# Point at which the Vector engine evacuates the transposed forget-gate column in the projection phase of a hand-synchronised hybrid attention and expert block

A Trainium2 kernel in raw Bass, reviewed for correctness before it was run.

## The reference

~~~python
import math
import jax
import jax.numpy as jnp
from jax import lax
import numpy as np
D_MODEL = 1024
BATCH = 1
SEQ = 256
DEPTH = 1
HEAD_DIM = D_MODEL // 16
N_FOX_HEADS = 8
N_MOBA_HEADS = 8
FOX_WIDTH = N_FOX_HEADS * HEAD_DIM
MOBA_WIDTH = N_MOBA_HEADS * HEAD_DIM
IN_COLS = 3 * FOX_WIDTH + N_FOX_HEADS + 3 * MOBA_WIDTH + 2 * D_MODEL
Q_BLOCK = 128
MOBA_BLOCK = 256
MOBA_TOPK = 3
MOBA_Q_CHUNK = 32
PEER_HEADS = 8
PEER_N_KEYS = 128
PEER_N_EXPERTS = PEER_N_KEYS * PEER_N_KEYS
PEER_TOPK = 16
PEER_QUERY_DIM = 256
PEER_HALF = PEER_QUERY_DIM // 2
PEER_TOKEN_CHUNK = 128
EPS = 1e-6
NEG = -1e30
kernel_name = "hybrid_fox_moba_peer_adaln_block"
def rms_norm(x, g):
    xf = x.astype(jnp.float32)
    y = xf * lax.rsqrt(jnp.mean(xf * xf, axis=-1, keepdims=True) + EPS)
    return (y * g.astype(jnp.float32)).astype(x.dtype)
def fox_attention(q, k, v, log_f):
    B, H, S, d = q.shape
    F = jnp.cumsum(log_f, axis=-1)
    nq = S // Q_BLOCK
    qb = q.reshape(B, H, nq, Q_BLOCK, d).transpose(2, 0, 1, 3, 4)
    Fq = F.reshape(B, H, nq, Q_BLOCK).transpose(2, 0, 1, 3)
    kpos = jnp.arange(S)
    scale = d ** -0.5
    def block(args):
        qi, Fi, i = args
        s = jnp.einsum('bhqd,bhkd->bhqk', qi, k).astype(jnp.float32) * scale
        s = s + Fi[..., None] - F[:, :, None, :]
        qpos = i * Q_BLOCK + jnp.arange(Q_BLOCK)
        s = jnp.where(kpos[None, :] <= qpos[:, None], s, NEG)
        p = jax.nn.softmax(s, axis=-1).astype(v.dtype)
        return jnp.einsum('bhqk,bhkd->bhqd', p, v)
    out = lax.map(block, (qb, Fq, jnp.arange(nq)))
    return out.transpose(1, 2, 0, 3, 4).reshape(B, H, S, d)
def moba_attention(q, k, v, slopes):
    B, H, S, d = q.shape
    nb = -(-S // MOBA_BLOCK)
    s_pad = nb * MOBA_BLOCK
    pad = ((0, 0), (0, 0), (0, s_pad - S), (0, 0))
    qp, kp, vp = jnp.pad(q, pad), jnp.pad(k, pad), jnp.pad(v, pad)
    kb = kp.reshape(B, H, nb, MOBA_BLOCK, d)
    vb = vp.reshape(B, H, nb, MOBA_BLOCK, d)
    k_mean = jnp.mean(kb.astype(jnp.float32), axis=3)
    n_sel = min(MOBA_TOPK, nb - 1)
    C = MOBA_Q_CHUNK
    nc = s_pad // C
    qc = qp.reshape(B, H, nc, C, d).transpose(2, 0, 1, 3, 4)
    scale = d ** -0.5
    offs = jnp.arange(MOBA_BLOCK)
    b_idx = jnp.arange(B)[:, None, None, None]
    h_idx = jnp.arange(H)[None, :, None, None]
    slope4 = slopes.astype(jnp.float32)[None, :, None, None]
    slope5 = slope4[..., None]
    def chunk(args):
        qi, ci = args
        t0 = ci * C
        bt = t0 // MOBA_BLOCK
        qpos = t0 + jnp.arange(C)
        k_own = lax.dynamic_index_in_dim(kb, bt, axis=2, keepdims=False)
        v_own = lax.dynamic_index_in_dim(vb, bt, axis=2, keepdims=False)
        own_pos = bt * MOBA_BLOCK + offs
        dist_own = (qpos[:, None] - own_pos[None, :]).astype(jnp.float32)
        s_own = jnp.einsum('bhqd,bhkd->bhqk', qi, k_own).astype(jnp.float32) * scale - slope4 * dist_own
        s_own = jnp.where(dist_own >= 0, s_own, NEG)
        if n_sel == 0:
            p = jax.nn.softmax(s_own, axis=-1).astype(v.dtype)
            return jnp.einsum('bhqk,bhkd->bhqd', p, v_own)
        gate = jnp.einsum('bhqd,bhnd->bhqn', qi.astype(jnp.float32), k_mean)
        gate = jnp.where(jnp.arange(nb) < bt, gate, NEG)
        _, sel = lax.top_k(gate, n_sel)
        k_g = kb[b_idx, h_idx, sel]
        v_g = vb[b_idx, h_idx, sel]
        sel_pos = sel[..., None] * MOBA_BLOCK + offs
        dist_sel = (qpos[None, None, :, None, None] - sel_pos).astype(jnp.float32)
        s_sel = jnp.einsum('bhqd,bhqnkd->bhqnk', qi, k_g).astype(jnp.float32) * scale - slope5 * dist_sel
        s_sel = jnp.where((sel < bt)[..., None], s_sel, NEG)
        logits = jnp.concatenate([s_sel.reshape(B, H, C, n_sel * MOBA_BLOCK), s_own], axis=-1)
        p = jax.nn.softmax(logits, axis=-1).astype(v.dtype)
        p_sel = p[..., :n_sel * MOBA_BLOCK].reshape(B, H, C, n_sel, MOBA_BLOCK)
        p_own = p[..., n_sel * MOBA_BLOCK:]
        return (jnp.einsum('bhqnk,bhqnkd->bhqd', p_sel, v_g)
                + jnp.einsum('bhqk,bhkd->bhqd', p_own, v_own))
    out = lax.map(chunk, (qc, jnp.arange(nc)))
    return out.transpose(1, 2, 0, 3, 4).reshape(B, H, s_pad, d)[:, :, :S]
def peer_ffn(h, w_q, sub_keys, u_tab, v_tab):
    B, S, D = h.shape
    T = B * S
    ht = h.reshape(T, D)
    q = (ht @ w_q).reshape(T, PEER_HEADS, 2, PEER_HALF)
    sc = jnp.einsum('thpc,hpnc->thpn', q, sub_keys).astype(jnp.float32)
    s1, i1 = lax.top_k(sc[:, :, 0], PEER_TOPK)
    s2, i2 = lax.top_k(sc[:, :, 1], PEER_TOPK)
    cand = (s1[..., :, None] + s2[..., None, :]).reshape(T, PEER_HEADS, PEER_TOPK * PEER_TOPK)
    cand_id = (i1[..., :, None] * PEER_N_KEYS + i2[..., None, :]).reshape(T, PEER_HEADS, PEER_TOPK * PEER_TOPK)
    top_s, pos = lax.top_k(cand, PEER_TOPK)
    eid = jnp.take_along_axis(cand_id, pos, axis=-1)
    g = jax.nn.softmax(top_s, axis=-1).astype(h.dtype)
    nc = T // PEER_TOKEN_CHUNK
    def chunk(args):
        hc, ec, gc = args
        a = jnp.einsum('cd,chkd->chk', hc, u_tab[ec])
        w = gc * jax.nn.gelu(a)
        return jnp.einsum('chk,chkd->cd', w, v_tab[ec])
    y = lax.map(chunk, (ht.reshape(nc, PEER_TOKEN_CHUNK, D),
                        eid.reshape(nc, PEER_TOKEN_CHUNK, PEER_HEADS, PEER_TOPK),
                        g.reshape(nc, PEER_TOKEN_CHUNK, PEER_HEADS, PEER_TOPK)))
    return y.reshape(B, S, D)
def setup_inputs(seed: int = 0) -> dict:
    key = jax.random.key(seed)
    ks = jax.random.split(key, 20)
    D = D_MODEL
    nrm = lambda k, shape, s: jax.random.normal(k, shape, jnp.float32) * s
    return {
        "x": nrm(ks[0], (BATCH, SEQ, D), 1.0),
        "c": nrm(ks[1], (BATCH, D), 1.0),
        "w_ada": nrm(ks[2], (DEPTH, D, 6 * D), D ** -0.5),
        "b_ada": nrm(ks[3], (DEPTH, 6 * D), 0.02),
        "norm1_g": 1.0 + nrm(ks[4], (DEPTH, D), 0.05),
        "w_in": nrm(ks[5], (DEPTH, D, IN_COLS), D ** -0.5),
        "b_fgate": jnp.linspace(1.0, 4.0, N_FOX_HEADS, dtype=jnp.float32)[None, :] + nrm(ks[6], (DEPTH, N_FOX_HEADS), 0.1),
        "fox_q_g": 1.0 + nrm(ks[7], (DEPTH, HEAD_DIM), 0.05),
        "fox_k_g": 1.0 + nrm(ks[8], (DEPTH, HEAD_DIM), 0.05),
        "moba_q_g": 1.0 + nrm(ks[9], (DEPTH, HEAD_DIM), 0.05),
        "moba_k_g": 1.0 + nrm(ks[10], (DEPTH, HEAD_DIM), 0.05),
        "w_up_fox": nrm(ks[11], (DEPTH, FOX_WIDTH, D), FOX_WIDTH ** -0.5),
        "w_up_moba": nrm(ks[12], (DEPTH, MOBA_WIDTH, D), MOBA_WIDTH ** -0.5),
        "w_out": nrm(ks[13], (DEPTH, D, D), D ** -0.5),
        "norm2_g": 1.0 + nrm(ks[14], (DEPTH, D), 0.05),
        "w_peer_q": nrm(ks[15], (DEPTH, D, PEER_HEADS * PEER_QUERY_DIM), D ** -0.5),
        "peer_sub_keys": nrm(ks[16], (DEPTH, PEER_HEADS, 2, PEER_N_KEYS, PEER_HALF), PEER_HALF ** -0.5),
        "peer_u": nrm(ks[17], (DEPTH, PEER_N_EXPERTS, D), D ** -0.5),
        "peer_v": nrm(ks[18], (DEPTH, PEER_N_EXPERTS, D), (PEER_HEADS * PEER_TOPK) ** -0.5),
    }
def reference(x, c, w_ada, b_ada, norm1_g, w_in, b_fgate, fox_q_g, fox_k_g, moba_q_g, moba_k_g,
              w_up_fox, w_up_moba, w_out, norm2_g, w_peer_q, peer_sub_keys, peer_u, peer_v):
    B, S, D = x.shape
    slopes = 2.0 ** (-8.0 * jnp.arange(1, N_MOBA_HEADS + 1, dtype=jnp.float32) / N_MOBA_HEADS)
    split_at = list(np.cumsum([FOX_WIDTH, FOX_WIDTH, FOX_WIDTH, N_FOX_HEADS,
                               MOBA_WIDTH, MOBA_WIDTH, MOBA_WIDTH, D_MODEL]))
    def heads(t, n_h):
        return t.reshape(B, S, n_h, HEAD_DIM).transpose(0, 2, 1, 3)
    def merge_heads(t):
        return t.transpose(0, 2, 1, 3).reshape(B, S, -1)
    silu_c = jax.nn.silu(c)
    for l in range(DEPTH):
        mod = (silu_c @ w_ada[l] + b_ada[l])[:, None, :]
        shift1, scale1, gate1, shift2, scale2, gate2 = jnp.split(mod, 6, axis=-1)
        h = rms_norm(x, norm1_g[l]) * (1.0 + scale1) + shift1
        z = h @ w_in[l]
        q_a, k_a, v_a, f_a, q_b, k_b, v_b, g_a, g_b = jnp.split(z, split_at, axis=-1)
        q_a = rms_norm(heads(q_a, N_FOX_HEADS), fox_q_g[l])
        k_a = rms_norm(heads(k_a, N_FOX_HEADS), fox_k_g[l])
        log_f = jax.nn.log_sigmoid((f_a + b_fgate[l]).astype(jnp.float32)).transpose(0, 2, 1)
        y_a = merge_heads(fox_attention(q_a, k_a, heads(v_a, N_FOX_HEADS), log_f))
        q_b = rms_norm(heads(q_b, N_MOBA_HEADS), moba_q_g[l])
        k_b = rms_norm(heads(k_b, N_MOBA_HEADS), moba_k_g[l])
        y_b = merge_heads(moba_attention(q_b, k_b, heads(v_b, N_MOBA_HEADS), slopes))
        mixed = jax.nn.sigmoid(g_a) * (y_a @ w_up_fox[l]) + jax.nn.sigmoid(g_b) * (y_b @ w_up_moba[l])
        x = x + gate1 * (mixed @ w_out[l])
        h2 = rms_norm(x, norm2_g[l]) * (1.0 + scale2) + shift2
        x = x + gate2 * peer_ffn(h2, w_peer_q[l], peer_sub_keys[l], peer_u[l], peer_v[l])
    return x
_drawn_inputs = setup_inputs
def setup_inputs(seed=0):
    import zlib
    import numpy as np
    out = dict(_drawn_inputs(seed))
    spreads = {}
    factors = {'b_ada': 3.555,
     'norm1_g': 3.81,
     'fox_q_g': 8.0,
     'fox_k_g': 8.0,
     'moba_q_g': 8.0,
     'moba_k_g': 8.0,
     'norm2_g': 7.963}
    for name, (base, spread) in spreads.items():
        noise = np.random.default_rng([zlib.crc32(name.encode()), seed]).standard_normal(out[name].shape)
        drawn = base * np.exp(spread * noise) if base else spread * noise
        out[name] = jnp.asarray(drawn.astype(out[name].dtype))
    for name, factor in factors.items():
        out[name] = (out[name] * factor).astype(out[name].dtype)
    return out
~~~

## The kernel before

This version deadlocked:

~~~text
DeadlockException: Deadlock detected!
simulate(): machine quiescent with 37 timeline(s) still parked — deadlock:
  core 0 I-1237: parked on SemWait { wait: SyncWait { sync_type: semaphore, id: 111, ant_name: Some("psum_item_ready"), wait_mode: sem_ge_imm, wait_value: Some(27), wait_reg: None }, receive_overhead_ns: 7 }
  core 0 I-1239: parked on DeviceAcquire { device: Engine { engine: DVE, component: WAIT_STAGE }, role: OTHER, parts: DeviceParts { mask: 65535, mode: 0 } }
  core 0 I-1241: parked on DeviceAcquire { device: Engine { engine: DVE, component: WAIT_STAGE }, role: OTHER, parts: DeviceParts { mask: 65535, mode: 0 } }
  core 0 I-1243: parked on DeviceAcquire { device: Engine { engine: DVE, component: WAIT_STAGE }, role: OTHER, parts: DeviceParts { mask: 65535, mode: 0 } }
  core 0 I-1245: parked on DeviceAcquire { device: Engine { engine: DVE, component: WAIT_STAGE }, role: OTHER, parts: DeviceParts { mask: 65535, mode: 0 } }
  core 0 I-1247: parked on DeviceAcquire { device: Engine { engine: DVE, component: WAIT_STAGE }, role: OTHER, parts: DeviceParts { mask: 65535, mode: 0 } }
  core 0 I-1249: parked on DeviceAcquire { device: Engine { engine: DVE, component: WAIT_STAGE }, role: OTHER, parts: DeviceParts { mask: 65535, mode: 0 } }
  core 0 I-1251: parked on DeviceAcquire { device: Engine { engine: DVE, component: WAIT_STAGE }, role: OTHER, parts: DeviceParts { mask: 65535, mode: 0 } }
[cut]
~~~

Parts that the change does not touch are left out, as marked.

~~~python
from contextlib import ExitStack
import concourse.bass as bass
from concourse import mybir
F32 = mybir.dt.float32
U32 = mybir.dt.uint32
I32 = mybir.dt.int32
ALU = mybir.AluOpType
ACT = mybir.ActivationFunctionType
AX_X = mybir.AxisListType.X
P = 128
EPS = 1e-6
NEG = -1e30
HD = 64
HEADS = 8
TOPK = 16
LISTS = 2 * HEADS
WIDE = 4
NARROW = 4
NCAND = WIDE * TOPK + (TOPK - WIDE) * NARROW
NW = 4
NL = 2
NU = 8
NV = 8
ND = 8
NB = 6
NS = 4
QA, KA, VA, QB, KB, VB = range(6)
NZ = 10
ADA = 12
ADA_FIRST = 4
# ... lines 31 to 53 left out
def z_order(tiles):
    items = ["f"]
    late = []
    for c in range(NZ):
        items += [("z", c, t) for t in range(tiles)]
        items += late
        late = [("qkT", c, t) for t in range(tiles)] if c in (QA, KA, QB, KB) else []
        if c == VA:
            items.append("Fcol")
    return items + late
def block_kernel(nc, x, c, w_ada, b_ada, norm1_g, w_in, b_fgate, fox_q_g, fox_k_g, moba_q_g, moba_k_g,
                 w_up_fox, w_up_moba, w_out, norm2_g, w_peer_q, peer_sub_keys, peer_u, peer_v, out):
    T, D = x.shape[1], x.shape[2]
    TILES = T // P
    KD = D // P
    HALF = D // 2
    NG = TILES * HEADS
    GW = HEADS * HD
    F_AT = 3 * GW
# ... lines 73 to 82 left out
    with ExitStack() as ctx:
        def sb(name, shape, dt=F32):
            return ctx.enter_context(nc.sbuf_tensor(name, shape, dt))
        def sem(name):
            return ctx.enter_context(nc.semaphore(name))
# ... lines 88 to 147 left out
        banks = [ctx.enter_context(nc.psum_tensor(f"bank{b}", [P, 512], F32)) for b in range(NB)]
        ps_y = ctx.enter_context(nc.psum_tensor("ps_y", [P, D], F32))
# ... lines 150 to 165 left out
        s_fexp = sem("exp_f_ready")
        s_fone = sem("one_plus_exp_ready")
        s_fln = sem("log_ready")
        s_F = sem("F_ready")
        s_mod = sem("modulation_ready")
        s_dg = sem("column_diagonal_ready")
        s_sc_max = sem("score_max_ready")
        s_exp = sem("exp_ready")
        s_prob = sem("prob_ready")
        s_x1 = sem("x1_ready")
        s_g0 = sem("top_scores_shifted")
        s_g1 = sem("top_scores_exp")
        s_eid = sem("expert_ids_ready")
        s_idx = sem("idx_ready")
        s_free = sem("row_slot_seen_free")
        s_u = [sem(f"u_landed{n}") for n in range(NU)]
        s_v = [sem(f"v_landed{n}") for n in range(NV)]
        s_ufree = sem("u_slots_free")
        s_vfree = sem("v_slots_free")
        s_gelu = sem("gelu_ready")
        s_ew = sem("expert_weights_ready")
        s_diag = sem("diag_ready")
        s_ytaken = sem("y_read")
        s_yrow = sem("y_row_ready")
        s_stored = sem("stored")
        def bank(key):
            return banks[plan[key] % NB]
        def await_item(eng, key):
            eng.wait_ge(s_item, plan[key] + 1)
        def read(ins, key):
            return ins.then_inc(s_bank[plan[key] % NB], 1)
        def await_read(eng, key):
            eng.wait_ge(s_bank[plan[key] % NB], plan[key] // NB + 1)
        def chunk_user(n):
            what, m = chunks[n]
            return {"ada": ("ada", m), "z": ("z", m, TILES - 1), "sk": ("skT", 3)}[what]
        def late_user(no):
            t, what = no // len(late), late[no % len(late)]
            return {"up": ("up", t) + what[1:], "out": ("o", t) + what[1:], "peer": ("qp", t) + what[1:]}[what[0]]
        block = ctx.enter_context(nc.Block())
        @block.sync
        def _(sp):
            def late_chunk(t, n):
                no = t * len(late) + n
                if no >= NL:
                    await_item(sp, late_user(no - NL))
                what = late[n]
                dst = late_ring[:, no % NL, :]
                if what[0] == "up":
                    src = (w_up_fox, w_up_moba)[what[2]][0].rearrange("(k p) n -> p k n", p=P)
                    src = src[:, :, what[1] * 512:(what[1] + 1) * 512]
                    dst = dst.rearrange("p (k n) -> p k n", n=512)
                else:
                    src = (w_out if what[0] == "out" else w_peer_q)[0].rearrange("(k p) n -> p k n", p=P)
                    src = src[:, :, what[1] * 256:(what[1] + 1) * 256]
                    dst = dst.rearrange("p (k n) -> p k n", n=256)
                sp.dma_start(dst, src).then_inc(s_late[no % NL], 16)
            sp.dma_start(x_sb[:], x[0].rearrange("(t p) d -> p t d", p=P)).then_inc(s_x, 16)
            for n, (what, m) in enumerate(chunks):
                if n >= NW:
                    await_item(sp, chunk_user(n - NW))
                dst = ring[:, n % NW, :, :]
                if what == "sk":
                    src = peer_sub_keys[0].rearrange("h q n c -> n (h q) c")
                    dst = dst[:, 0:4, :].rearrange("p k (l c) -> p (k l) c", c=P)
                else:
                    w = (w_ada if what == "ada" else w_in)[0].rearrange("(k p) n -> p k n", p=P)
                    at = m * 512 if what == "ada" else z_at[m]
                    src = w[:, :, at:at + 512]
                sp.dma_start(dst, src).then_inc(s_chunk[n % NW], 16)
            for t in range(TILES):
                for n in range(len(late)):
                    late_chunk(t, n)
            for t in range(TILES):
                sp.wait_ge(s_yrow, t + 1)
                sp.dma_start(out[0, t * P:(t + 1) * P, :], wide[:]).then_inc(s_stored, 16)
            sp.wait_ge(s_stored, 16 * TILES)
        @block.gpsimd
        def _(pool):
            pool.memset(ones[:], 1.0).then_inc(s_pool, 1)
            pool.memset(ident[:], 0.0).then_inc(s_pool, 1)
            pool.memset(mask[:], 0.0).then_inc(s_pool, 1)
            pool.memset(sel[:], 0.0).then_inc(s_pool, 1)
            pool.iota(dist_i, pattern=[[-1, T]], base=P, channel_multiplier=1).then_inc(s_pool, 1)
            pool.iota(iota_i[:], pattern=[[1, TOPK]], base=0, channel_multiplier=0).then_inc(s_pool, 1)
            pool.wait_ge(s_pool, 6)
            pool.affine_select(out=ident[:], in_=ident[:], compare_op=ALU.not_equal, fill=1.0, base=0,
                               pattern=[[-1, P]], channel_multiplier=1).then_inc(s_const, 1)
            pool.affine_select(out=mask[:], in_=mask[:], compare_op=ALU.is_ge, fill=NEG, base=P,
                               pattern=[[-1, T]], channel_multiplier=1).then_inc(s_const, 1)
            pool.affine_select(out=sel[:], in_=sel[:], compare_op=ALU.not_equal, fill=1.0, base=0,
                               pattern=[[-1, HEADS], [0, P]], channel_multiplier=1).then_inc(s_const, 1)
            pool.tensor_copy(dist[:], dist_i).then_inc(s_pool, 1)
            pool.tensor_copy(iota_f[:], iota_i[:]).then_inc(s_const, 1)
            pool.wait_ge(s_pool, 7)
            pool.affine_select(out=dist[:], in_=dist[:], compare_op=ALU.is_ge, fill=-NEG, base=P,
                               pattern=[[-1, T]], channel_multiplier=1).then_inc(s_const, 1)
            pool.sem_inc(s_ufree, NU)
            pool.sem_inc(s_vfree, NV)
            def take(i, r):
                pool.wait_ge(s_eid, i + 1)
                pool.sem_inc(s_free, 1)
                pool.tensor_copy(idx[:, r, :], eid[:, bass.ds(i * TOPK, TOPK)]).then_inc(s_idx, 1)
                pool.wait_ge(s_idx, i + 1)
                pool.sem_inc(s_free, 1)
            def fetch_u(i, k, r):
                pool.wait_ge(s_ufree, i * TOPK + k + 1)
                pool.sem_inc(s_free, 1)
                pool.indirect_dma_start(
                    ubuf[:, k % NU, :], None, peer_u[0],
                    bass.IndirectOffsetOnAxis(ap=idx[:, r, k:k + 1], axis=0)).then_inc(s_u[k % NU], 16)
            def fetch_v(i, k, r):
                pool.wait_ge(s_vfree, i * TOPK + k + 1)
                pool.sem_inc(s_free, 1)
                pool.indirect_dma_start(
                    vbuf[:, k % NV, :], None, peer_v[0],
                    bass.IndirectOffsetOnAxis(ap=idx[:, r, k:k + 1], axis=0)).then_inc(s_v[k % NV], 16)
            take(0, 0)
            for k in range(TOPK):
                fetch_u(0, k, 0)
            with pool.Fori(0, (NG - 1) // 3) as n:
                for j in range(3):
                    i = n * 3 + (1 + j)
                    take(i, (j + 1) % 3)
                    for k in range(TOPK):
                        fetch_u(i, k, (j + 1) % 3)
                        fetch_v(i - 1, k, j)
            for k in range(TOPK):
                fetch_v(NG - 1, k, 0)
        @block.vector
        def _(dve):
            steps = [0]
            def link(ins):
                steps[0] += 1
                ins.then_inc(s_dve, 1)
                dve.wait_ge(s_dve, steps[0])
            roots = [0]
            squares = [0]
            def inverse_root(n, count):
                v, r, q, m = (nrm[:, j, 0:count] for j in range(4))
                roots[0] += 1
                dve.tensor_scalar(v, ss[:, 0:count], 1.0 / n, EPS, ALU.mult, ALU.add).then_inc(s_var, 1)
                dve.wait_ge(s_root, roots[0])
                link(dve.reciprocal(r, q))
                link(dve.tensor_tensor(m, r, r, ALU.mult))
                link(dve.tensor_tensor(m, m, v, ALU.mult))
                link(dve.tensor_scalar(m, m, -0.5, 1.5, ALU.mult, ALU.add))
                link(dve.tensor_tensor(v, r, m, ALU.mult))
            def modulation(first, last):
                for n in range(first, last):
                    key = ("ada", n)
                    await_item(dve, key)
                    read(dve.tensor_tensor(mod[:, 4 * n:4 * n + 4], bank(key)[:, 0:4],
                                           cols[:, 24 + 4 * n:28 + 4 * n], ALU.add), key)
                await_read(dve, ("ada", last - 1))
            await_item(dve, "cols")
            read(dve.tensor_copy(cols[:], bank("cols")[:, 0:76]), "cols")
            await_read(dve, "cols")
            link(dve.tensor_scalar(cols[:, 72:73], cols[:, 72:73], HD ** -0.5, None, ALU.mult))
            link(dve.tensor_scalar(cols[:, 74:75], cols[:, 74:75], HD ** -0.5, None, ALU.mult))
            dve.wait_ge(s_sig, 1)
            dve.tensor_tensor(silu[:], silu[:], cols[:, 0:KD], ALU.mult).then_inc(s_silu, 1)
            for t in range(TILES):
                dve.wait_ge(s_sq, t + 1)
                inverse_root(D, 1)
                if t:
                    await_item(dve, ("xT", t - 1, 1))
                dve.tensor_scalar(wide[:], x_sb[:, t, :], nrm[:, 0, 0:1], None, ALU.mult).then_inc(s_xn, 1)
                dve.wait_ge(s_xn, t + 1)
                if t == 0:
                    modulation(0, ADA_FIRST)
                    link(dve.scalar_tensor_tensor(out=a1[:], in0=mod[:, 8:16], scalar=1.0, in1=cols[:, 8:16],
                                                  op0=ALU.add, op1=ALU.mult))
                for h in range(2):
                    key = ("xT", t, h)
                    await_item(dve, key)
                    for j in range(4):
                        k = 4 * h + j
                        ins = dve.tensor_scalar(hT[:, k, t * P:(t + 1) * P], bank(key)[:, j * P:(j + 1) * P],
                                                a1[:, k:k + 1], mod[:, k:k + 1], ALU.mult, ALU.add)
                    read(ins, key)
            def forget_gates():
                xs, a, b, neg = (fx[:, n, :] for n in range(4))
                await_item(dve, "f")
                dve.wait_ge(s_small, 14 * 16)
                read(dve.tensor_scalar(xs, bank("f")[0:HEADS, 0:T], bf[:, 0:1], None, ALU.add), "f")
                await_read(dve, "f")
                link(dve.scalar_tensor_tensor(out=a, in0=xs, scalar=-1.0, in1=xs, op0=ALU.mult, op1=ALU.min))
                dve.tensor_scalar(xs, xs, 0.0, None, ALU.min).then_inc(s_fneg, 1)
                dve.wait_ge(s_fneg, 1)
                dve.wait_ge(s_fexp, 1)
                dve.tensor_scalar(b, b, 1.0, None, ALU.add).then_inc(s_fone, 1)
                dve.wait_ge(s_fln, 1)
                link(dve.tensor_tensor(xs, xs, a, ALU.subtract))
                link(dve.memset(b, 1.0))
                link(dve.tensor_tensor_scan(a, b, xs, 0.0, ALU.mult, ALU.add))
                dve.tensor_scalar(neg, a, -1.0, None, ALU.mult).then_inc(s_F, 1)
            forget_gates()
            norms = 0
            for c_ in range(NZ):
                if c_ == VB:
                    await_item(dve, "Fcol")
                    dve.tensor_copy(fcol[:].rearrange("p t h -> p (t h)"),
                                    bank("Fcol")[:, 0:TILES * HEADS]).then_inc(s_bank[plan["Fcol"] % NB], 1)
                if c_ not in (QA, KA, QB, KB):
                    continue
                for t in range(TILES):
                    key = ("z", c_, t)
                    dve.wait_ge(s_sq, TILES + norms + 1)
                    link(dve.tensor_reduce(ss[:], tmp[:, norms % 2, :].rearrange("p (h d) -> p h d", d=HD),
                                           AX_X, ALU.add))
                    inverse_root(HD, HEADS)
                    if norms >= 2:
                        pc, pt = [(a, b) for a in (QA, KA, QB, KB) for b in range(TILES)][norms - 2]
                        await_item(dve, ("qkT", pc, pt))
                    ins = dve.tensor_tensor(
                        qn[:, norms % 2, :].rearrange("p (h d) -> p h d", d=HD),
                        bank(key)[:].rearrange("p (h d) -> p h d", d=HD),
                        nrm[:, 0, :].unsqueeze(2).to_broadcast([P, HEADS, HD]), ALU.mult)
                    read(ins, key)
                    norms += 1
            modulation(ADA_FIRST, ADA)
            dve.scalar_tensor_tensor(out=a2[:], in0=mod[:, 32:40], scalar=1.0, in1=cols[:, 16:24],
                                     op0=ALU.add, op1=ALU.mult).then_inc(s_mod, 1)
            for r in range(4):
                for h in range(2):
                    key = ("row", r, h)
                    await_item(dve, key)
                    read(dve.tensor_copy(rows[:, r, h * HALF:(h + 1) * HALF], bank(key)[:]), key)
            def attention(t, g):
                nk = (t + 1) * P
                n0 = (t * 2 + g) * HEADS
                par = g
                for s in range(HEADS + 1):
                    if s < HEADS:
                        key = ("S", t, g, s)
                        sl = score[:, s % NS, 0:nk]
                        await_item(dve, key)
                        if n0 + s >= NS:
                            o = n0 + s - NS
                            await_item(dve, ("PT", o // (2 * HEADS), o // HEADS % 2, o % HEADS))
                        if g == 0:
                            ins = dve.scalar_tensor_tensor(out=sl, in0=bank(key)[:, 0:nk], scalar=fcol[:, t, s:s + 1],
                                                           in1=mask[:, T - nk:T], op0=ALU.add, op1=ALU.add)
                        else:
                            ins = dve.scalar_tensor_tensor(out=sl, in0=dist[:, T - nk:T], scalar=-slopes[s],
                                                           in1=bank(key)[:, 0:nk], op0=ALU.mult, op1=ALU.add)
                        read(ins, key)
                        await_read(dve, key)
                        link(dve.tensor_reduce(mx[:, par, s:s + 1], sl, AX_X, ALU.max))
                        dve.tensor_scalar(mx[:, par, s:s + 1], mx[:, par, s:s + 1], -1.0, None,
                                          ALU.mult).then_inc(s_sc_max, 1)
                    if s >= 1:
                        o = s - 1
                        dve.wait_ge(s_exp, n0 + o + 1)
                        link(dve.reciprocal(rsum[:, par, o:o + 1], rsum[:, par, o:o + 1]))
                        po = score[:, o % NS, 0:nk]
                        dve.tensor_scalar(po, po, rsum[:, par, o:o + 1], None, ALU.mult).then_inc(s_prob, 1)
            def up(t):
                for c_ in range(2):
                    for g in range(2):
                        key = ("up", t, c_, g)
                        await_item(dve, key)
                        if t == 0 and c_ == 0 and g == 0:
                            for u in range(TILES):
                                for m in range(6, NZ):
                                    await_read(dve, ("z", m, u))
                        read(dve.tensor_tensor(tmp[:, g, :], gates[:, t, 2 * g + c_, :], bank(key)[:], ALU.mult), key)
                        await_read(dve, key)
                    dve.tensor_tensor(wide[:, c_ * 512:(c_ + 1) * 512], tmp[:, 0, :], tmp[:, 1, :],
                                      ALU.add).then_inc(s_xn, 1)
                    dve.wait_ge(s_xn, TILES + t * 3 + c_ + 1)
            def out_part(t):
                for q in range(4):
                    key = ("o", t, q)
                    cut = slice(q * 256, (q + 1) * 256)
                    await_item(dve, key)
                    read(dve.tensor_tensor(tmp[:, q % 2, 0:256], bank(key)[:, 0:256], rows[:, 0, cut], ALU.mult), key)
                    await_read(dve, key)
                    dve.tensor_tensor(x_sb[:, t, cut], x_sb[:, t, cut], tmp[:, q % 2, 0:256],
                                      ALU.add).then_inc(s_x1, 1)
                    dve.wait_ge(s_x1, t * 4 + q + 1)
                dve.wait_ge(s_sq, TILES + 4 * TILES + t + 1)
                inverse_root(D, 1)
                link(dve.scalar_tensor_tensor(out=h2[:, t, :], in0=x_sb[:, t, :], scalar=nrm[:, 0, 0:1],
                                              in1=rows[:, 1, :], op0=ALU.mult, op1=ALU.mult))
                dve.tensor_tensor(h2[:, t, :], h2[:, t, :], rows[:, 2, :], ALU.add).then_inc(s_xn, 1)
                dve.wait_ge(s_xn, TILES + t * 3 + 3)
            def top16(values, indices, scores, n):
                for half in range(2):
                    cut = slice(8 * half, 8 * half + 8)
                    for l in range(n):
                        ins = dve.max(values(l)[:, cut], scores(l))
                    link(ins)
                    for l in range(n):
                        ins = dve.max_index(indices(l)[:, cut], values(l)[:, cut], scores(l))
                    link(ins)
                    if half == 0:
                        for l in range(n):
                            ins = dve.match_replace(scores(l), values(l)[:, cut], scores(l), -3.0e38)
                        link(ins)
            def choose_keys(t, part):
                for n in (2 * part, 2 * part + 1):
                    await_read(dve, ("sc", t, n))
                top16(lambda l: v16[:, part * 8 + l, :], lambda l: i16[:, part * 8 + l, :],
                      lambda l: sc[:, (part * 8 + l) * P:(part * 8 + l + 1) * P], 8)
            def choose_experts(t):
                s1 = v16[:].rearrange("p (h q) k -> p h q k", q=2)
                link(dve.tensor_copy(i16f, i16[:]))
                c1 = cand[:, :, 0:WIDE * TOPK].rearrange("p h (a b) -> p h a b", b=TOPK)
                c2 = cand[:, :, WIDE * TOPK:NCAND].rearrange("p h (a b) -> p h a b", b=NARROW)
                link(dve.tensor_tensor(c1, s1[:, :, 0, 0:WIDE].unsqueeze(3).to_broadcast([P, HEADS, WIDE, TOPK]),
                                       s1[:, :, 1, :].unsqueeze(2).to_broadcast([P, HEADS, WIDE, TOPK]), ALU.add))
                link(dve.tensor_tensor(
                    c2, s1[:, :, 0, WIDE:TOPK].unsqueeze(3).to_broadcast([P, HEADS, TOPK - WIDE, NARROW]),
                    s1[:, :, 1, 0:NARROW].unsqueeze(2).to_broadcast([P, HEADS, TOPK - WIDE, NARROW]), ALU.add))
                p3 = pos[:].rearrange("p (h k) -> p h k", k=TOPK)
                top16(lambda l: tv[:, l, :], lambda l: p3[:, l, :], lambda l: cand[:, l, :], HEADS)
                gt = g_sb[:, t * P:(t + 1) * P].rearrange("p (h k) -> p h k", k=TOPK)
                dve.tensor_tensor(gt, tv[:], tv[:, :, 0:1].to_broadcast([P, HEADS, TOPK]),
                                  ALU.subtract).then_inc(s_g0, 1)
                lo, hi, l2, h2_ = (pw[:, n, :] for n in range(4))
                af, bf_, m, d = (pf[:, n, :] for n in range(4))
                link(dve.tensor_scalar(hi, pos[:], 4, None, ALU.logical_shift_right))
                link(dve.tensor_scalar(lo, pos[:], TOPK - 1, None, ALU.bitwise_and))
                link(dve.tensor_scalar(h2_, pos[:], 2, None, ALU.logical_shift_right))
                link(dve.tensor_scalar(l2, pos[:], NARROW - 1, None, ALU.bitwise_and))
                link(dve.tensor_scalar(m, pos[:], float(WIDE * TOPK), None, ALU.is_ge))
                link(dve.scalar_tensor_tensor(out=d, in0=h2_, scalar=float(WIDE - WIDE * TOPK // NARROW), in1=hi,
                                              op0=ALU.add, op1=ALU.subtract))
                link(dve.tensor_tensor(d, d, m, ALU.mult))
                link(dve.tensor_tensor(af, d, hi, ALU.add))
                link(dve.tensor_tensor(d, l2, lo, ALU.subtract))
                link(dve.tensor_tensor(d, d, m, ALU.mult))
                link(dve.tensor_tensor(bf_, d, lo, ALU.add))
                ii = i16f.rearrange("p (h q) k -> p h q k", q=2)
                oh = sc.rearrange("p (h k r) -> p h k r", h=HEADS, k=TOPK)
                oh2 = sc.rearrange("p (k r) -> p k r", r=TOPK)
                for rank, q, to in ((af, 0, m), (bf_, 1, d)):
                    link(dve.tensor_tensor(oh2, rank.unsqueeze(2).to_broadcast([P, P, TOPK]),
                                           iota_f[:].unsqueeze(1).to_broadcast([P, P, TOPK]), ALU.is_equal))
                    link(dve.tensor_tensor(oh, oh, ii[:, :, q, :].unsqueeze(2).to_broadcast([P, HEADS, TOPK, TOPK]),
                                           ALU.mult))
                    link(dve.tensor_reduce(to, oh2, AX_X, ALU.add))
                dve.scalar_tensor_tensor(out=eid[:, t * P:(t + 1) * P], in0=m, scalar=float(P), in1=d,
                                         op0=ALU.mult, op1=ALU.add).then_inc(s_eid, HEADS)
                dve.wait_ge(s_g1, t + 1)
                link(dve.tensor_reduce(gsum[:, 0, :], gt, AX_X, ALU.add))
                link(dve.reciprocal(gsum[:, 1, :], gsum[:, 0, :]))
                link(dve.tensor_tensor(gt, gt, gsum[:, 1, :].unsqueeze(2).to_broadcast([P, HEADS, TOPK]), ALU.mult))
            stages = [lambda t: attention(t, 0), lambda t: attention(t, 1), up, out_part,
                      lambda t: choose_keys(t, 0), lambda t: choose_keys(t, 1), choose_experts]
            def dots(i, par, t):
                for k in range(TOPK):
                    dve.wait_ge(s_u[k % NU], i * (16 * (TOPK // NU)) + 16 * (k // NU + 1))
                    dve.tensor_tensor_reduce(ubuf[:, k % NU, :], ubuf[:, k % NU, :], h2[:, t, :], 1.0, 0.0,
                                             ALU.mult, ALU.add, adot[:, par, k:k + 1]).then_inc(s_ufree, 1)
                dve.wait_ge(s_gelu, i + 1)
                dve.tensor_tensor(ew[:, par, :], g_sb[:, bass.ds(i * TOPK, TOPK)], gel[:],
                                  ALU.mult).then_inc(s_ew, 1)
            def finish(t):
                dve.wait_ge(s_vfree, NV + (t + 1) * HEADS * TOPK)
                if t:
                    dve.wait_ge(s_stored, 16 * t)
                dve.tensor_tensor(wide[:], ps_y[:], rows[:, 3, :], ALU.mult).then_inc(s_ytaken, 1)
                dve.wait_ge(s_ytaken, t + 1)
                dve.tensor_tensor(wide[:], wide[:], x_sb[:, t, :], ALU.add).then_inc(s_yrow, 1)
            for stage in stages:
                stage(0)
            for i in range(HEADS):
                dots(i, i % 2, 0)
                if i < len(stages):
                    stages[i](1)
            dots(HEADS, 0, 1)
            finish(0)
            dots(HEADS + 1, 1, 1)
            with dve.Fori(1, HEADS // 2) as n:
                for j in range(2):
                    dots(n * 2 + (HEADS + j), j, 1)
            finish(1)
        @block.scalar
        def _(act):
            for n, (src, at) in enumerate(((c, 0), (norm1_g, 8), (norm2_g, 16))):
                act.dma_start(raw[at:at + KD, :], src.rearrange("a (k p) -> (a k) p", p=P)).then_inc(s_small, 16)
            act.dma_start(raw[24:72, :], b_ada.rearrange("a (k p) -> (a k) p", p=P)).then_inc(s_small, 16)
            for n, src in enumerate((fox_q_g, fox_k_g, moba_q_g, moba_k_g)):
                for h in range(2):
                    act.dma_start(raw[72 + n:73 + n, h * HD:(h + 1) * HD], src).then_inc(s_small, 16)
            act.dma_start(bf[:], b_fgate.rearrange("a h -> h a")).then_inc(s_small, 16)
            act.dma_start(wf[:], w_in[0].rearrange("(k p) n -> p k n", p=P)[:, :, F_AT:F_AT + HEADS]) \
               .then_inc(s_small, 16)
            rooted = [0]
            def root(count):
                rooted[0] += 1
                act.wait_ge(s_var, rooted[0])
                act.activation(nrm[:, 2, 0:count], nrm[:, 0, 0:count], ACT.Sqrt).then_inc(s_root, 1)
            await_read(act, "cols")
            act.activation(silu[:], cols[:, 0:KD], ACT.Sigmoid).then_inc(s_sig, 1)
            for t in range(TILES):
                if t == 0:
                    act.wait_ge(s_x, 16)
# ... lines 567 to 572 left out
            act.activation(fx[:, 1, :], fx[:, 2, :], ACT.Ln).then_inc(s_fln, 1)
            qk_items = [("z", a, b) for a in (QA, KA, QB, KB) for b in range(TILES)]
            qk = 0
            behind = []
            def qk_out():
                c_, t = behind.pop(0)
                key = ("qkT", c_, t)
                await_item(act, key)
                place = (QA, KA, QB, KB).index(c_)
                ins = act.activation(qkT[:, place, :, t * P:(t + 1) * P],
                                     bank(key)[:].rearrange("p (a n) -> p a n", n=P), ACT.Copy,
                                     scale=cols[:, 72 + place:73 + place])
                read(ins, key)
            for c_ in range(NZ):
                for t in range(TILES):
                    key = ("z", c_, t)
                    await_item(act, key)
                    if c_ in (QA, KA, QB, KB):
                        if qk >= 2:
                            await_read(act, qk_items[qk - 2])
                        act.activation(tmp[:, qk % 2, :], bank(key)[:], ACT.Square).then_inc(s_sq, 1)
                        qk += 1
                        root(HEADS)
                        behind.append((c_, t))
                    elif c_ in (VA, VB):
                        read(act.activation(v_sb[:, t, 0 if c_ == VA else 1, :], bank(key)[:], ACT.Copy), key)
                    else:
                        read(act.activation(gates[:, t, c_ - 6, :], bank(key)[:], ACT.Sigmoid), key)
                while behind and behind[0][0] < c_:
                    qk_out()
            while behind:
# ... lines 604 to 695 left out
        def _(pe):
# ... lines 697 to 772 left out
            def attention(t, g):
                nk = (t + 1) * P
                n0 = (t * 2 + g) * HEADS
                if t == 0 and g == 0:
                    for c_ in (QA, KA, QB, KB):
                        for u in range(TILES):
                            await_read(pe, ("qkT", c_, u))
                    for u in range(TILES):
                        await_read(pe, ("z", VA, u))
                        await_read(pe, ("z", VB, u))
                for s in range(HEADS + 3):
                    if s < HEADS:
# ... lines 785 to 814 left out
            def up(t):
                for p_ in range(4):
                    for g in range(2):
                        if p_ == 3:
                            await_read(pe, ("y", t, g, p_))
                for c_ in range(2):
                    for g in range(2):
                        w = late_chunk(t, ("up", c_, g), 512)
                        b = fill(("up", t, c_, g))
                        for k in range(4):
                            ins = pe.matmul(b[:], yT[:, g, k, :], w[:, k, :], start=(k == 0), stop=(k == 3))
# ... lines 826 to 885 left out
_INS = ["x", "c", "w_ada", "b_ada", "norm1_g", "w_in", "b_fgate", "fox_q_g", "fox_k_g", "moba_q_g", "moba_k_g",
        "w_up_fox", "w_up_moba", "w_out", "norm2_g", "w_peer_q", "peer_sub_keys", "peer_u", "peer_v"]
def kernel(**inputs):
# ... lines 889 to 893 left out
    for name in _INS:
        a = np.ascontiguousarray(inputs[name])
        arrays[f"in_{name}"] = a
        args.append(nc.dram_tensor(f"in_{name}", a.shape, mybir.dt.from_np(a.dtype), kind="ExternalInput").ap())
    out = nc.dram_tensor("out_y", inputs["x"].shape, F32, kind="ExternalOutput").ap()
# ... lines 899 to 902 left out
~~~

## The change

All PSUM results of the projection phase pass through a ring of six banks, numbered in the order in which the Tensor engine produces them. The item `Fcol` holds the cumulative log forget gates, turned into one column per head. The change has the Vector engine copy that item to `fcol` just before it normalises the `QB` columns, where it previously did so after `KB`. The bank is then given back in time for the item six places later in the ring.

~~~diff
--- before.py
+++ after.py
@@ -362,9 +362,9 @@
                 dve.tensor_scalar(neg, a, -1.0, None, ALU.mult).then_inc(s_F, 1)
             forget_gates()
             norms = 0
             for c_ in range(NZ):
-                if c_ == VB:
+                if c_ == QB:
                     await_item(dve, "Fcol")
                     dve.tensor_copy(fcol[:].rearrange("p t h -> p (t h)"),
                                     bank("Fcol")[:, 0:TILES * HEADS]).then_inc(s_bank[plan["Fcol"] % NB], 1)
                 if c_ not in (QA, KA, QB, KB):
~~~

## The check

The check is the build for the chip, then a run in the instruction-level simulator with its race detector on. The run must end, and the outputs must be finite and agree with the reference within bounds. The ways it can end:

A. it passes
B. a data race: two accesses to the same memory (SBUF, PSUM or DRAM) that nothing orders, a PSUM bank conflict among them
C. a semaphore race: a wait that different increments can meet, or an increment or clear that is not ordered with a wait and can change what the wait sees
D. deadlock or hang: instructions wait on each other for ever, whether the build finds the cycle, the simulator stops, or the run times out
E. NaN or inf turns up in an output or on the way
F. wrong values: finite, but they differ from the reference by more than the check allows
G. a read of memory that was never written or still holds another tile's data, or an access out of bounds
H. the build refuses the kernel: no space, an operand or instruction that the hardware rules do not allow, or a check of the builder such as low-precision accumulation
I. the chip stops the program with an error

## The review, before the run

**Reconstructing the old stop.** With `TILES` = 2, the items before `z_order` appear to be `cols`, four `ada` and four `xT`, nine in all. That gives f=9, z(QA)=10,11, z(KA)=12,13, qkT(QA)=14,15, z(VA)=16,17, qkT(KA)=18,19 and Fcol=20. After it come z(QB)=21,22, z(KB)=23,24, qkT(QB)=25,26, z(VB)=27,28 and qkT(KB)=29,30.

The parked wait for 27 is item 26, `("qkT", QB, 1)`, so the numbering agrees with the message. Items 26 and 20 share bank 2 (`plan[key] % NB`, `NB` = 6). The Vector engine asked for item 26 at norms=7, but it released item 20 only at `VB`, which comes after. That is a closed cycle.

**The new place, `if c_ == QB`.** Here norms=4, and the engine waits for s_item ≥ 21. What item 20 and its predecessors need:
- Items 16 and 17 reuse the banks of 10 and 11, read at norms 0 and 1.
- Items 18 and 19 reuse the banks of 12 and 13, read at norms 2 and 3. Their `qn` inputs are written by those same instructions.
- Item 20 reuses the bank of 14, which the Scalar engine reads in `qk_out` at the end of its `KA` pass. That pass needs `s_var` up to norms=3, and `inverse_root` posts each before the `qkT` wait at the same norms; the one `qkT` wait ahead of the last post is for item 14, which needs nothing of that pass.
- The gate values are ready: `forget_gates()` ends with `s_F` before the loop.

Nothing item 20 needs lies behind the new wait.

**Onward from there.**
- Items 21 to 25 need 15 to 19, all read by the Scalar engine without help from QB.
- Item 26 needs 20, now read.
- Items 27 and 28 need 21 and 22 (norms 4 and 5).
- Item 29 needs 23. Norms=6 reads it after waiting for item 25.
- Item 30 needs 24. Norms=7 reads it after waiting for item 26.
- The gate items from 31 on need 25 and 26, which the Scalar engine drains after its `KB` pass.

No second cycle appears in this phase.

**Counts.** The copy still adds exactly one to `s_bank[plan["Fcol"] % NB]`. Bank 2 sees items 2, 8, 14, 20 and 26 in that order, each fill following the previous read, so no increment can stand in for another.

**Data order.** `fcol` is written once. Its readers in `attention(t, 0)` are on the same engine, behind many `link` waits. The PSUM read follows `await_item`, and the Tensor engine cannot refill the bank before the increment, so there is no bank conflict.

**Other visible code.**
- `qn` reuse waits for the `qkT` item two norms earlier, and `tmp` reuse waits for the read of `qk_items[qk - 2]`.
- `score` slots wait for PT four heads back. That probability is emitted one step after its own S step, so the wait can be met.
- `s_xn` counts are 2 at the start plus 3 per tile, matching the waits. `s_sq` counts 2 + 8 + t + 1.
- `s_ufree` starts at 8, so load m needs m+1, which is right for eight slots. `s_u` gets two landings of 16 per group per slot, matching `i * (16 * (TOPK // NU))`.
- `finish(0)` comes after `dots(8)`. The last V rows of group 7 are interleaved with the U rows of group 8, which `dots(8)` frees first.
- The dynamic loop covers groups 10 to 15.
- Candidates: 4×16 + 12×4 = 112 contains every pair with (a+1)(b+1) ≤ 16. The offset −12 decodes the second part correctly.
- `dist` equals q − k for both tiles, and masked entries are finite.

**Least trusted.** The code after item 26 had not been reached by the stopped run on the Vector engine. Parts of the Tensor and Scalar programs and the aliased views (`sc`, `i16f`, `dist_i`) are not shown. A further bank cycle around `row` and `skT`, or an unordered reuse of an aliased buffer, cannot be excluded. The visible halves of the protocols are consistent.

Chances: A 0.65, B 0.10, C 0.04, D 0.10, E 0.02, F 0.05, G 0.02, H 0.01, I 0.01.

Forecast: A

## The result

The version passed the check.

## Why

**What decides it.** The earlier version stopped with its head instruction parked on `psum_item_ready` at `wait_value: Some(27)`, and the other printed lines are queued at the Vector engine's `WAIT_STAGE`. A wait on s_item for 27 asks for item 26, since `await_item` waits for `plan[key] + 1`. If nine items precede `z_order` (an inference, as the start of the plan is left out), that order gives `Fcol` = 20 and `("qkT", QB, 1)` = 26. Both fall in bank 2, because 20 and 26 leave the same remainder by `NB = 6`.

In the old Vector code, the wait for item 26 comes first: `await_item(dve, ("qkT", pc, pt))` at `norms` = 7, in the `KB` pass. The read that frees item 20 came later, under `if c_ == VB:`. The Tensor engine could not fill item 26 before that read, and the Vector engine could not reach the read before item 26. The change moves the read ahead of that wait, and the run now ends.

**Why the new place is not too early.** At `if c_ == QB:` the counter `norms` is 4, so the Vector engine has already read items 10 to 13.
- Items 18 and 19 take the banks of 12 and 13. Their `qn` inputs come from those same reads.
- Item 20 takes the bank of 14, which the Scalar engine frees in `qk_out` after its `KA` tiles. The variances its `root` calls wait for there were posted on `s_var` by `inverse_root` at `norms` 2 and 3.
- The gate values are finished by `forget_gates()`, before the loop.

So item 20 waits for nothing that stands behind `await_item(dve, "Fcol")`.

**Where a small slip would break it (not run).** Under `c_ == KA` the Vector engine would wait for item 20 with item 12 still unread. Item 18 needs bank 0 from item 12 and precedes item 20 in the order, so the run would stop again. Under `c_ == KB` the read would still precede the wait at `norms` = 7, and the visible lines show no cycle.

**Order of the data.** The copy keeps its one increment, `.then_inc(s_bank[plan["Fcol"] % NB], 1)`. Leaving that increment off (not run) would keep item 26 waiting. `fcol` is written once, and its readers in `attention(t, 0)` come later on the same engine, behind many `link` waits. The `z` banks of the q and k columns have two readers. The Scalar engine's `Square` posts `s_sq`, and the Vector engine's releasing read follows `dve.wait_ge(s_sq, TILES + norms + 1)`, so no bank is given back under the first reader.

**What came after the old stop.** The Vector code beyond that wait was not reached by the stopped run and was exercised by the passing one: the `row` copies, attention, expert choice and the dynamic loop. The check's end, race detector and comparison cover it for these inputs.

**Not settled.** The body of `fill`, the start of the plan and parts of the Tensor and Scalar programs are left out. Their agreement with the bank order is inferred from the value 27 and from the pass. Other sequence lengths, with another `TILES`, were not run.

## On a chip

The simulator pass does not show how near-ties in the top-k choices fall on silicon: the Trainium skill, "ScalarE: Activation LUTs", measures `Exp` off by up to 165 ULP on inputs in [1,2), and the kernel's attention results feed the scores that select experts. Nothing shown says whether the simulator uses the same tables, and no chip run is shown.

## The review in hindsight

The forecast was right. The step that decided it was rebuilding the item numbers and matching them to the message: "The parked wait for 27 is item 26, `("qkT", QB, 1)`, so the numbering agrees with the message." That turned an assumed plan into one tied to a run, and placed items 20 and 26 in the same bank.

The review then tested the move from both sides. It checked that nothing item 20 needs lies behind the new wait, and it followed the bank predecessors of items 21 to 30 for a second cycle. Naming the Vector code beyond the old stop as the least trusted place was also sound, since the earlier run gave no evidence there.

One gap is small. For the `z` banks it names the releasing read but not the Scalar engine's `Square`, which reads the same bank. The `s_sq` wait is what makes a single release safe.

## What to carry to other kernels

When results pass through a ring of banks in a fixed order, number the items and compare each consumer's program order with the ring. The engine whose read releases item n must make that read before it waits for item n plus the ring size, or for anything that depends on it. When such a read is moved earlier, also check that no predecessor of its item needs a read that now stands behind the new wait. A wait value in a deadlock message can be used to test the numbering.
